# A change to a kernel

A Trainium2 kernel in raw Bass. Each change is traced through the code before it is run; then its result is given, and at the end why.

## The inputs

From the reference program:

~~~python
D_MODEL = 1024
BATCH = 1
SEQ = 256
DEPTH = 1
N_META = 16
NORM_EPS = 1e-6
HG_HEADS = 8
HG_DK = D_MODEL // HG_HEADS
HG_DV = D_MODEL // HG_HEADS
HG_WIDTH = HG_HEADS * HG_DK
HG_CHUNK = 16
MLA_HEADS = 8
QK_NOPE = 128
QK_ROPE = 64
V_HEAD = 128
Q_LORA = 256
KV_LORA = 256
ROPE_THETA = 10000.0
ATTN_BLOCK = 128
FFN_HIDDEN = ((8 * D_MODEL + 3 * 256 - 1) // (3 * 256)) * 256
IN_SIZES = (HG_WIDTH, HG_WIDTH, HG_WIDTH, HG_WIDTH,
            Q_LORA, KV_LORA, QK_ROPE,
            D_MODEL, D_MODEL)
IN_COLS = sum(IN_SIZES)
N_MIXERS = 4
N_HEADS = 16
GROUP_HEADS = N_HEADS // N_MIXERS
HEAD_DIM = D_MODEL // N_HEADS
GROUP_WIDTH = GROUP_HEADS * HEAD_DIM
MOBA_BLOCK = 256
MOBA_TOPK = 3
NSA_KV_HEADS = 1
NSA_CMP_LEN = 32
NSA_CMP_STRIDE = 16
NSA_CMP_HIDDEN = 2 * HEAD_DIM
NSA_SEL_BLOCK = 64
NSA_SEL_TOPN = 16
NSA_WINDOW = 512
DIFF_QK_DIM = HEAD_DIM // 2
SWA_KV_HEADS = 2
SWA_WINDOW = 128
D_FF = 4 * D_MODEL
CONV_WIDTH = 3
Q_BLOCK = 128
GATHER_Q_BLOCK = 32
def setup_inputs(seed=0):
    out = dict(first_inputs(seed))
    for name, value in second_inputs(seed + 1).items():
        if name != "x":
            out[name + "_2"] = value
    return out
def setup_inputs(seed=0):
    import zlib
    import numpy as np
    out = dict(_drawn_inputs(seed))
    spreads = {}
    factors = {'b_gate': 8.0,
     'lb_logits': 4.298,
     'q_a_norm_g': 8.0,
     'kv_a_norm_g': 6.545,
     'mix_post_g': 2.757,
     'ffn_pre_g': 2.751,
     'ffn_post_g': 3.948,
     'attn_pre_norm_2': 3.36,
     'attn_post_norm_2': 17.121,
     'ffn_pre_norm_2': 13.314,
     'ffn_post_norm_2': 96.056,
     'nsa_cmp_pos_k_2': 29.227,
     'nsa_cmp_b1_k_2': 200.0,
     'nsa_cmp_pos_v_2': 13.855,
     'nsa_cmp_b1_v_2': 200.0,
     'diff_lambda_q1_2': 8.0,
     'diff_lambda_k1_2': 4.932,
     'diff_lambda_q2_2': 8.0,
     'diff_lambda_k2_2': 7.206,
     'diff_subln_2': 31.865,
     'swa_sinks_2': 200.0,
     'ffn_conv_b_2': 37.917,
     'hg_norm_g': 4.969}
    for name, (base, spread) in spreads.items():
        noise = np.random.default_rng([zlib.crc32(name.encode()), seed]).standard_normal(out[name].shape)
        drawn = base * np.exp(spread * noise) if base else spread * noise
        out[name] = jnp.asarray(drawn.astype(out[name].dtype))
    for name, factor in factors.items():
        out[name] = (out[name] * factor).astype(out[name].dtype)
    return out
~~~

## The kernel

This version passes the check below. Parts that the changes do not touch are left out, as marked.

~~~python
import numpy as np
import concourse.bass as bass
from concourse import mybir
from concourse.alu_op_type import AluOpType as ALU
from contextlib import ExitStack
FP = mybir.dt.float32
FR = mybir.dt.float32r
U8 = mybir.dt.uint8
ACT = mybir.ActivationFunctionType
AX = mybir.AxisListType
D = 1024
NM = 16
T1 = 272
HID1 = 22
HID2 = 32
LAG = 3
EPS = 1e-6
NEG = -1e30
NRAW = 3
NUNIT = 4
# ... lines 21 to 27 left out
KORD2 = [0, 1, 2, 3, 6, 7, 4, 5]
def stream_blocks():
# ... lines 30 to 78 left out
    def ffn(first, up_name, up_off, down, nt):
        for i in range(nt + LAG):
            if i < nt:
                a_tile(first, 8, rng(128 * i))
                a_tile(up_name, 8, rng(up_off + 128 * i))
            if i >= LAG:
                for j in range(8):
                    b.append((down, 128 * (i - LAG), rng(128 * j)))
# ... lines 87 to 132 left out
def constants():
# ... lines 134 to 153 left out
    end = np.arange(15) * 16 + 31
# ... lines 155 to 159 left out
    lev = np.zeros((128, 5, 64), np.float32)
# ... lines 161 to 165 left out
class Tok:
    def __init__(self, eng, fn, after, sem=None, val=0):
        self.eng, self.fn, self.after = eng, fn, after
        self.sem, self.val, self.used, self.inc = sem, val, sem is not None, 16 if sem is not None else 1
        self.end = 0.0
# ... lines 171 to 179 left out
class Queues:
# ... lines 181 to 191 left out
    def op(self, eng, fn, after=(), sem=None, val=0, cost=0.0):
        t = Tok(eng, fn, flat(after) + ([self.gate.pop(eng)] if eng in self.gate else []), sem, val)
        if sem is None:
            t.end = self.clock[eng] = self.when(eng, t.after, cost)
        else:
            first = self.when("sp", t.after, 60.0)
            self.clock["dma"] = max(self.clock["dma"], first) + cost
            t.end = self.clock["dma"] + 1500.0
        self.step_end = max(self.step_end, t.end)
        for a in t.after:
            a.used = True
        self.q[eng].append(t)
        return t
    def now(self):
        return [self.q[e][-1] for e in ("pe", "act", "dve", "pool") if self.q[e]]
    def count(self):
        for e, q in self.q.items():
            n = 0
            for t in q:
                if t.inc == 1 and t.used:
                    n += 1
                    t.sem, t.val = self.sems[e], n
    def emit(self, name, eng):
        seen = {}
        for t in self.q[name]:
            need = {}
            for a in t.after:
                if a.sem.name not in need or need[a.sem.name][1] < a.val:
                    need[a.sem.name] = (a.sem, a.val)
# ... lines 221 to 225 left out
            if t.used:
                ins.then_inc(t.sem, t.inc)
class Slot:
    def __init__(self, ap):
        self.ap, self.free, self.busy = ap, [], False
class Ring:
    def __init__(self, slots):
        self.slots, self.n = slots, 0
    def idle(self):
        return sum(not s.busy for s in self.slots)
    def get(self):
        idle = [s for s in self.slots if not s.busy]
        assert idle, "every slot is taken"
        s = min(idle, key=lambda x: (max([t.end for t in x.free], default=0.0), self.slots.index(x)))
        s.busy = True
        return s
def give(s, *toks):
    s.free, s.busy = flat(toks), False
# ... lines 244 to 253 left out
def blend(Q, jobs, width, fill=()):
    jobs, fill = list(jobs), list(fill)
    live = []
    Q.beside = True
# ... lines 258 to 282 left out
    Q.beside = False
def program(nc, dr):
    ctx = ExitStack()
    with ctx:
        def sb(name, cols, dt=FP):
            return ctx.enter_context(nc.sbuf_tensor(name, [128, cols], dt))
        Q = Queues({e: ctx.enter_context(nc.semaphore("done_" + e)) for e in ("pe", "act", "dve", "pool", "sp")})
        PE, AC, DV, PO, SP = "pe", "act", "dve", "pool", "sp"
# ... lines 291 to 295 left out
        def mm(out, l, r, start, stop, after=(), skip=False):
            c = max(size(r), size(l)) / 2.4 * (1 if l.dtype == FR else 4)
            return Q.op(PE, lambda e: e.matmul(out, l, r, start=start, stop=stop, skip_group_check=skip), after, cost=c)
        def tr(out, i, after=()):
            k = i.shape[0]
            return Q.op(PE, lambda e: e.transpose(out, i, ident[0:k, 0:k]), [after, t_id], cost=109.0)
        def dcost(out, eng=DV, rate=1.04):
            return 90.0 + size(out) * (rate if eng == DV else 2.3)
        def tt(out, a, b, op, after=(), eng=DV):
            return Q.op(eng, lambda e: e.tensor_tensor(out, a, b, op), after, cost=dcost(out, eng))
        def ts(out, a, s1, s2, op0, op1=None, after=(), eng=DV):
            c = dcost(out, eng)
            if op1 is None:
                return Q.op(eng, lambda e: e.tensor_scalar(out, a, s1, None, op0), after, cost=c)
            return Q.op(eng, lambda e: e.tensor_scalar(out, a, s1, s2, op0, op1), after, cost=c)
        def stt(out, a, s, b, op0, op1, after=()):
            return Q.op(DV, lambda e: e.scalar_tensor_tensor(out, a, s, b, op0, op1), after, cost=dcost(out))
        def ttr(out, a, b, op0, op1, init, acc, after=()):
            return Q.op(DV, lambda e: e.tensor_tensor_reduce(out=out, in0=a, in1=b, scale=1.0, scalar=init,
                                                             op0=op0, op1=op1, accum_out=acc), after,
                        cost=dcost(out) + 60)
        def red(out, a, op, after=()):
            return Q.op(DV, lambda e: e.tensor_reduce(out, a, AX.X, op), after, cost=dcost(a))
        def vcp(out, a, after=()):
            return Q.op(DV, lambda e: e.tensor_copy(out, a), after, cost=dcost(out))
        def rcp(out, a, after=()):
            return Q.op(DV, lambda e: e.reciprocal(out, a), after, cost=dcost(out, rate=8.3))
        def act(out, a, f, after=(), bias=0.0, scale=1.0, acc=None):
            return Q.op(AC, lambda e: e.activation(out, a, f, bias=bias, scale=scale, accum_out=acc), after,
                        cost=(95.0 if acc is None else 280.0) + 0.833 * size(a))
        def acp(out, a, after=(), scale=1.0):
            return act(out, a, ACT.Copy if isinstance(scale, float) else ACT.Identity, after, scale=scale)
        def load(dst, src, after=(), eng=SP):
            s = ctx.enter_context(nc.semaphore(f"ld{len(loads)}"))
            loads.append(s)
            return Q.op(eng, lambda e: e.dma_start(dst, src), after, sem=s, val=16, cost=1500.0)
# ... lines 332 to 335 left out
        lev = sb("lev", 320, U8)
        sm = sb("sm", NSM)
        st = sb("st", 256)
        post = sb("post", 1024)
        X = sb("X", 2048)
        raw = [sb(f"raw{i}", SLABW) for i in range(NRAW)]
        WH = [sb(f"wh{i}", 1024, FR) for i in range(NUNIT)]
        WL = [sb(f"wl{i}", 1024, FR) for i in range(NUNIT)]
        R1 = sb("R1", 2 * 8 * T1, FR)
# ... lines 345 to 348 left out
        banks = [Slot(ctx.enter_context(nc.psum_tensor(f"pb{i}", [128, 512], FP))) for i in range(8)]
# ... lines 350 to 356 left out
        ones = C("ones")
        def fa(off, n, p=128):
            assert off + n <= NFA, (off, n)
            return FA[0:p, off:off + n]
        stn = [0]
        def stat(n=1):
            if stn[0] + n > 256:
                stn[0] = 0
            stn[0] += n
            return st[:, stn[0] - n:stn[0]]
        t_x = [load(X[:, 1024 * c:1024 * c + 1024], dr["x"][0, 128 * c:128 * c + 128, :]) for c in range(2)]
        XM = fa(0, 1024, 16)
        t_xm = load(XM, dr["meta"])
        t_id = load(cst[:, 0:128], dr["cst"][:, 0:128])
        t_sm = load(sm[:, :], dr["sm"])
        t_cst = []
        NU = 2 * NSLAB
        slab_sem = [ctx.enter_context(nc.semaphore(f"slab{i}")) for i in range(NRAW)]
        slab_tok, split_tok, unit_free = {}, {}, {}
        def load_slab(s):
# ... lines 377 to 379 left out
            dst, src = raw[s % NRAW][:, :], dr["w"][s]
            slab_tok[s] = Q.op(SP, lambda e: e.dma_start(dst, src), after,
                               sem=slab_sem[s % NRAW], val=16 * (s // NRAW + 1), cost=2900.0)
        def split(u, eng=DV):
            if u >= NU:
                return
            s, h = u // 2, u % 2
            r = raw[s % NRAW][:, 1024 * h:1024 * h + 1024]
            hi, lo = WH[u % NUNIT][:, :], WL[u % NUNIT][:, :]
            w = [slab_tok[s], unit_free.get(u - NUNIT)]
            if Q.when(AC, w, 1050.0) > Q.when(DV, w, 620.0) + 1500.0:
                a = Q.op(DV, lambda e: e.tensor_copy(hi, r), w, cost=620.0)
            else:
                a = act(hi, r, ACT.Copy, w)
            if eng == DV and Q.when(DV, [a], 1150.0) > Q.when(PO, [a], 2450.0) + (-1500.0 if Q.beside else 500.0):
                eng = PO
            b = tt(lo, r, rf(hi), ALU.subtract, [a], eng)
            split_tok[u] = [a, b]
            if h == 1:
                load_slab(s + NRAW)
        for s in range(NRAW):
# ... lines 401 to 407 stand in the diff
            u, o = i // 8, i % 8
            assert o + n <= 8
            cur[0] += n
            sl = slice(128 * o, 128 * o + 128 * n)
            return WH[u % NUNIT][:, sl], WL[u % NUNIT][:, sl], split_tok[u], (u if o + n == 8 else None)
        def done(u, tok, eng=DV):
            if u is not None:
                unit_free[u] = [tok]
                split(u + NUNIT, eng)
        def prod3(out, lh, ll, rh, rl, first, last, after, skip=False):
            mm(out, lh, rh, first, False, after, skip)
            mm(out, lh, rl, False, False, (), skip)
            return mm(out, ll, rh, False, last, (), skip)
        def gemm_a(ntiles, kt, act_h, act_l, T, ready, evac, ring):
            for n in range(ntiles):
                bk = ring.get()
                for k in range(kt):
                    wh, wl, wt, end = take()
                    t = prod3(bk.ap[:, 0:T], wh, wl, act_h(k), act_l(k), k == 0, k == kt - 1,
                              [wt, bk.free if k == 0 else None, ready(k)])
                    done(end, t)
                    if k == 3 and kt == 8:
                        yield
                evac(n, bk, t)
                yield
        def rstd(ssq, dim, after, p=128, n=1):
            v = stat(n)[0:p]
            r = stat(n)[0:p]
            a = ts(v, ssq, 1.0 / dim, EPS, ALU.mult, ALU.add, after)
            a = act(v, v, ACT.Sqrt, [a])
            return r, rcp(r, v, [a])
        def split_act(val, h, l, after, scale=1.0):
            a = acp(h, val, after, scale)
            if isinstance(scale, float) and scale == 1.0:
                b = tt(l, val, rf(h), ALU.subtract, [a])
# ... lines 443 to 501 stand in the diff
        Qr = fa(o, 2048).rearrange("p (h t) -> p h t", h=8); oQ = o; o += 2048
        SG = fa(o, 2048).rearrange("p (h t) -> p h t", h=8); o += 2048
        Vt = fa(o, 2048).rearrange("p (c n) -> p c n", c=2); oV = o; o += 2048
        AT = fa(o, 2048).rearrange("p (x t) -> p x t", x=16); oA = o; o += 2048
        Vm = fa(o, 1024, 16); o += 1024
        KT = fa(o, 1024); KmT = fa(o, 1024, 16); o += 1024
        Fm = fa(o, 128).rearrange("p (h t) -> p h t", h=8); o += 128
        Km = fa(o, 128).rearrange("p (h t) -> p h t", h=8); o += 128
        Tt = [None] + [fa(o + 2048 - (4096 >> j), 2048 >> j) for j in range(1, 8)]; o += 2048
        sgr = Ring([Slot(Tt[1][:, i * T1:(i + 1) * T1]) for i in range(3)])
        lbt = fa(o, 24); o += 24
        assert o <= NFA
        mxl, e0, e1 = lbt[:, 0:8], lbt[:, 8:16], lbt[:, 16:24]
        for e_ in (PE, AC, DV, PO):
            Q.gate[e_] = t_cst[0]
        a = tt(mxl, S_("lb0"), S_("lb1"), ALU.max, [t_sm])
        a = [tt(e0, S_("lb0"), mxl, ALU.subtract, [a]), tt(e1, S_("lb1"), mxl, ALU.subtract, [a])]
        a = act(lbt[:, 8:24], lbt[:, 8:24], ACT.Exp, a)
        a = tt(e1, e0, e1, ALU.add, [a])
        a = rcp(e1, e1, [a])
        a = tt(e0, e0, e1, ALU.mult, [a])
        t_lb = ts(e1, e0, -1.0, 1.0, ALU.mult, ALU.add, [a])
        tF, tK, tKm, tQ, tG = {}, {}, {}, {}, {}
        first_f = [u_done, Q.now()]
        def ev_f(n, bk, t):
            s = sgr.get()
            a = act(s.ap, bk.ap[:, 0:T1], ACT.Sigmoid, [t, s.free, first_f])
            give(bk, a)
            b1 = ts(Fr[:, n, :], s.ap[:, NM:T1], e1[:, n:n + 1], e0[:, n:n + 1], ALU.mult, ALU.add, [a, t_lb, first_f])
            b2 = ts(Fm[:, n, :], s.ap[:, 0:NM], e1[:, n:n + 1], e0[:, n:n + 1], ALU.mult, ALU.add)
            b3 = ts(Kr[:, n, :], Fr[:, n, :], -1.0, 1.0, ALU.mult, ALU.add, [b1])
            b4 = ts(Km[:, n, :], Fm[:, n, :], -1.0, 1.0, ALU.mult, ALU.add, [b2])
            give(s, b2)
            tF[n], tK[n], tKm[n] = b2, b3, b4
        UHk, ULk = (lambda k: UH1[:, k, :]), (lambda k: UL1[:, k, :])
        UHr, ULr = (lambda k: UH1[:, k, NM:T1]), (lambda k: UL1[:, k, NM:T1])
        ready_u = lambda k: t_u[k]
        for _ in gemm_a(8, 8, UHk, ULk, T1, ready_u, ev_f, ringA):
            pass
        tV = []
        for nh in range(2):
            bk = [ringA.get() for _ in range(3)]
            cols = [(0, 128), (16, 128), (144, 128)]
            for k in range(8):
                wh, wl, wt, end = take(4)
                for i, (c0, m) in enumerate(cols):
                    t = prod3(bk[i].ap[:, :], UH1[:, k, c0:c0 + m], UL1[:, k, c0:c0 + m], wh, wl, k == 0, k == 7,
                              [wt, bk[i].free])
                done(end, t)
            a = acp(Vm[:, 512 * nh:512 * nh + 512], bk[0].ap[0:16, :], [t, first_f])
            give(bk[0], a)
            for c in range(2):
                a = acp(Vt[:, c, 512 * nh:512 * nh + 512], bk[c + 1].ap[:, :], [t, first_f])
                give(bk[c + 1], a)
            tV.append(a)
        def ev_silu(dst, tks):
            def ev(n, bk, t):
                a = act(dst[:, n, :], bk.ap[:, 0:256], ACT.Sigmoid, [t])
                b = tt(dst[:, n, :], bk.ap[:, 0:256], dst[:, n, :], ALU.mult, [a])
# ... lines 561 to 563 left out
        for _ in gemm_a(8, 8, UHr, ULr, 256, ready_u, ev_silu(Qr, tQ), ringA):
            pass
        ringB = Ring([banks[i] for i in (4, 5, 6, 7)])
        ringA = Ring([banks[i] for i in (0, 1, 2)])
        bSSQ = banks[3]
# ... lines 569 to 581 left out
        def meta_part():
# ... lines 583 to 585 left out
            for j in range(4):
# ... lines 587 to 589 left out
                if j < 3:
                    nt = KT[:, 64 * j:64 * j + (64 >> j)]
# ... lines 592 to 617 left out
        def hgrn_group(g):
# ... lines 619 to 622 left out
            tk, tq = [tK[h] for h in hs], [tQ[h] for h in hs]
            tot, ttot = ff, [tF[h] for h in hs]
            av = AT[:, 8 * g:8 * g + 8, :]
            last = None
            for lv in range(-1, 7):
# ... lines 628 to 640 left out
                else:
# ... lines 642 to 647 left out
                    src = bk.ap[:, :].rearrange("p (x b s) -> p x b s", x=8, b=nb)
                    dst = av.rearrange("p x (b two s) -> p x b two s", two=2, s=sz)
# ... lines 650 to 655 left out
                    else:
                        for b in range(nb):
                            r0 = 2 * sz * b
# ... lines 659 to 662 left out
                last = cps
                if lv < 0:
                    tq = [tt(qf, qf, ff, ALU.mult, [w, tq, ttot])]
                else:
# ... lines 667 to 670 left out
                    tk = [tt(kv[:, :, 0, :], kv[:, :, 0, :], tv[:, :, 1:2].broadcast_to([128, nb, 1 << j]), ALU.mult, [w, ttot, tk])]
                    tq = [tt(qv[:, :, 1, :], qv[:, :, 1, :], tv[:, :, 0:1].broadcast_to([128, nb, 1 << j]), ALU.mult, [w, ttot, tq])]
                    nt = Tt[j + 1][:, (1024 >> (j + 1)) * g:(1024 >> (j + 1)) * (g + 1)]
# ... lines 674 to 697 left out
            s2 = S2[:, 512 * g:512 * g + 512].rearrange("p (h v) -> p h v", h=4)
            s1 = S1[:, 512 * g:512 * g + 512].rearrange("p (h v) -> p h v", h=4)
# ... lines 700 to 711 left out
        def hgrn_out(g):
# ... lines 713 to 717 left out
            for b in range(2):
                bk = ringB.get()
                for i in range(2):
                    h = 4 * g + 2 * b + i
                    for c in range(2):
                        dst = bk.ap[:, 256 * i + 128 * c:256 * i + 128 * c + 128]
                        mm(dst, Vt[:, c, 128 * h:128 * h + 128], AT[:, 2 * h + c, :], True, False, [bk.free, t_Q7[g], tV])
                        S = S1 if c == 0 else S2
# ... lines 726 to 728 left out
                sq = sqr
# ... lines 730 to 776 left out
        def latent_norm(src, T, n_t, gain, H, L, res):
            yield from until(lambda: len(n_t) == 2 and ringT.idle())
            s = ringT.get()
            sq = (s.ap, sq2)
# ... lines 781 to 829 left out
        ph = Q.now()
# ... lines 831 to 867 left out
        ringA = Ring([banks[i] for i in (0, 1, 2)])
        ringB = Ring([banks[i] for i in (4, 5, 6, 7, 3)])
        def kv_values():
            for nh in range(2):
                bks = [ringA.get() for _ in range(3)]
                for k in range(2):
                    wh, wl, wt, end = take(4)
# ... lines 875 to 898 left out
        def latents_out():
# ... lines 900 to 902 left out
            yield from gemm_a(8, 2, lambda k: cqh[:, k, :], lambda k: cql[:, k, :], 256, lambda k: t_cq[k],
                              ev_copy(QN, 256, tQN, ph), ringA)
            yield from gemm_a(8, 2, lambda k: cqh[:, k, :], lambda k: cql[:, k, :], 256, lambda k: t_cq[k], ev_rope,
                              ringA)
            c_dead.append(Q.q[PE][-1])
# ... lines 908 to 912 left out
        def mla_head(h):
            yield from until(lambda: c_dead and ringP.idle())
            Q.step_end = max(t.end for t in (tKN[h], tQN[h], tQP[h // 2])) + 250.0
# ... lines 916 to 918 left out
            S = sl.ap
# ... lines 920 to 922 left out
            mx, nm_, sm_, ri = stat(2), stat(2), stat(2), stat(2)
            bs = []
            for c in range(2):
# ... lines 926 to 931 left out
                b = ttr(S[:, off[c]:off[c] + nk], bk.ap[:, 0:nk], C("m1")[:, 272 - nk:272], ALU.add, ALU.max,
                        2 * NEG, mx[:, c:c + 1], [w, sl.free])
                give(bk, b)
                bs.append(b)
            b = ts(nm_, mx, -MS, None, ALU.mult, None, bs)
            yield
            es = []
            for c in range(2):
                Sc = S[:, off[c]:off[c] + w_[c]]
                es.append(act(Sc, Sc, ACT.Exp, [b], bias=nm_[:, c:c + 1], scale=MS, acc=sm_[:, c:c + 1]))
            b = rcp(ri, sm_, es)
            tp = []
            for c in range(2):
                Sc = S[:, off[c]:off[c] + w_[c]]
                tp.append(ts(Sc, Sc, ri[:, c:c + 1], None, ALU.mult, None, [b]))
# ... lines 947 to 951 left out
            tr(bk.ap[:, 0:128], S[:, 16:144], [tp[0], bk.free])
            tr(bm.ap[0:16, 0:128], S[:, 0:16], [bm.free])
            tr(bk.ap[:, 128:256], S[:, 160:288], [tp[1]])
            tr(bk.ap[:, 256:384], S[:, 288:416])
            w = tr(bm.ap[0:16, 128:256], S[:, 144:160])
            give(sl, w)
            a1 = acp(PT, bk.ap[:, 0:384], [w, pt.free])
            a2 = vcp(PTm, bm.ap[0:16, 0:256], [w, pt.free])
            give(bk, a1)
# ... lines 961 to 964 left out
            mm(bk.ap[:, 0:256], VM[:, 0, vh], PT[:, 0:256], True, False, [a1, a2, bk.free, tKN["v"]])
# ... lines 966 to 974 left out
        tYa, tMX = {}, {}
        def ev_ya(n, bk, t):
            b = stt(GA0[:, n, :], GA0[:, n, :], 1.0, bk.ap[:, 0:256], ALU.add, ALU.mult, [t, tGate[n]])
            give(bk, b)
            tYa[n] = b
        def ev_yb(n, bk, t):
            g = GA1[:, n, :]
            b = stt(g, g, 1.0, bk.ap[:, 0:256], ALU.add, ALU.mult, [t, tGate[8 + n]])
            give(bk, b)
            b = tt(g, g, GA0[:, n, :], ALU.add, [b, tYa[n]])
            tMX[n] = split_act(g, MXh[:, n, :], MXl[:, n, :], [b, ga_dead], 0.5)
        def ya():
# ... lines 987 to 992 stand in the diff
            ks = list(ks)
            last = kt - 1 if last is None else last
            got = [[take(4), take(4)] for _ in ks]
            t = [None, None]
            for c in range(2):
                for k, g in zip(ks, got):
                    for h in range(2):
                        wh, wl, wt, end = g[h]
                        t[c] = prod3(ACC[c][h].ap[:, :], H(k)[:, 128 * c:128 * c + 128], L(k)[:, 128 * c:128 * c + 128],
                                     wh, wl, k == first, k == last, [wt, rdy(k), ACC[c][h].free if k == first else None])
            return t, [g[1][3] for g in got]
        ACC = [[banks[4], banks[5]], [banks[6], banks[7]]]
        ringA = Ring([banks[i] for i in (0, 1, 2, 3)])
        def out_head(H, L, rdy, kord):
            for k in range(4):
                while not rdy(kord[k]):
                    yield "wait"
# ... lines 1010 to 1037 stand in the diff
            scr = Ring([Slot((fa(4096 + 512 * i, 256), fa(4096 + 512 * i + 256, 256))) for i in range(4)])
            for s in hid.slots + scr.slots:
                s.free = ph
            made = {}
            for i in range(nt):
                if True:
                    pair = []
                    gen = gemm_a(2, 8, lambda k: U2h[:, k, :], lambda k: U2l[:, k, :], 256, lambda k: t_u2[k],
                                 lambda n, bk, t: pair.append((bk, t)), ringA)
                    for _ in gen:
                        pass
                    s = scr.get()
                    hs = hid.get()
                    (bg, tg), (bu, tu) = pair
                    b = hidden(i, bg, tg, bu, tu, s)
                    give(s, b)
                    x = split_act(s.ap[1], hs.ap[0], hs.ap[1], [b, hs.free])
                    give(s, x)
                    made[i] = (hs, x)
                if i >= LAG:
                    k = i - LAG
                    t, ends = gemm_b(ACC, [k], nt, lambda k: made[k][0].ap[0], lambda k: made[k][0].ap[1],
                                     lambda k: [made[k][1]])
# ... lines 1061 to 1072 stand in the diff
            b = tt(s.ap[1], s.ap[0], bu.ap[:, 0:256], ALU.mult, [a, tu])
            give(bu, b)
            return b
        t_x2 = ffn(HID1, t_u2, hidden1, "ffn_post")
        t_u2 = norm2("attn_pre", t_x2)
        ph = Q.now()
        o = 0
        mq = fa(o, 512).rearrange("p (n t) -> p n t", n=2); o += 512
        mk = fa(o, 512).rearrange("p (n t) -> p n t", n=2); o += 512
        TM1 = fa(o, 1024).rearrange("p (c n) -> p c n", c=2); o += 1024
        TM2 = fa(o, 768).rearrange("p (c n) -> p c n", c=2); o += 768
        nkc = fa(o, 256); o += 256
        nq = fa(o, 512).rearrange("p (n t) -> p n t", n=2); o += 512
# ... lines 1086 to 1105 left out
        ringP = Ring([Slot(fa(oS + 384 * i, 384)) for i in range(7)])
        ringPT = Ring([Slot(fa(oPT + 384 * i, 384)) for i in range(5)])
        for s in ringP.slots + ringPT.slots:
            s.free = ph
        MIh = R3[:, 0:2048].rearrange("p (k t) -> p k t", k=8)
        MIl = R3[:, 2048:4096].rearrange("p (k t) -> p k t", k=8)
        tk = {}
        def tiles(names):
            def ev(n, bk, t):
                name, dst = names[n]
                a = acp(dst, bk.ap[:, 0:256], [t, ph])
                give(bk, a)
                tk[name] = a
            return gemm_a(len(names), 8, lambda k: U2h[:, k, :], lambda k: U2l[:, k, :], 256, lambda k: t_u2[k], ev, ringA)
        tBI = {}
        def biases(m, dst, base, scale, after):
            r = []
            for h in range(4):
                r.append(ts(dst[:, 256 * h:256 * h + 256], base, SLOPES[m + 4 * h] / scale, None, ALU.mult, None,
                            after, eng=PO))
            tBI[m] = r
        biases(0, BI, C("dmc"), 0.125, ph)
        biases(1, BI2, C("dmc"), 0.125, ph)
        biases(3, BI3, C("dms"), 0.125, ph)
        t_win = [Q.op(PO, lambda e, x=x: e.memset(x, 0.0), [ph], cost=700.0) for x in wins]
        mapped = {}
        def have(*keys):
            yield from until(lambda: all(k in tk for k in keys))
            Q.step_end = max(tk[k].end for k in keys) + 250.0
            yield
        def proj_a():
            yield from tiles([("mq0", mq[:, 0, :]), ("mq1", mq[:, 1, :]), ("mk0", mk[:, 0, :]), ("mk1", mk[:, 1, :])])
            bk = [ringA.get() for _ in range(2)]
            for k in range(8):
                wh, wl, wt, end = take(4)
                for c in range(2):
                    t = prod3(bk[c].ap[:, :], U2h[:, k, 128 * c:128 * c + 128], U2l[:, k, 128 * c:128 * c + 128],
                              wh, wl, k == 0, k == 7, [wt, bk[c].free])
                done(end, t)
                if k % 2:
                    yield
            for c in range(2):
                a = acp(TM1[:, c, :], bk[c].ap[:, :], [t])
                give(bk[c], a)
            tk["tm1"] = a
            yield
        def proj_b():
            yield from tiles([("nkc", nkc), ("nq0", nq[:, 0, :]), ("nq1", nq[:, 1, :]), ("nks", nks)])
            bk = [ringA.get() for _ in range(3)]
            for k in range(8):
                wh, wl, wt, end = take(4)
# ... lines 1157 to 1176 left out
        ringA = Ring([banks[i] for i in (0, 1, 2)])
# ... lines 1178 to 1180 left out
        def maps(S, q, k, bias, scale, after, free, tbias, sink=None, mark=None):
# ... lines 1182 to 1201 left out
            for c in range(2):
                es.append(act(S[:, cols[c]], S[:, cols[c]], ACT.Exp, [b], bias=nm_[:, c:c + 1], scale=scale,
                              acc=sm_[:, c:c + 1]))
# ... lines 1205 to 1222 left out
        def pv(pt, V, after):
            yield from until(ringB.idle)
            PT = pt.ap
# ... lines 1226 to 1404 left out
        w1_free = {}
        w1sem = [ctx.enter_context(nc.semaphore(f"w1_{i}")) for i in range(2)]
        def load_w1(q):
            dst, src = w1b[q % 2], dr["w1"][q]
            w1_tok[q] = Q.op(PO, lambda e: e.dma_start(dst, src), [w1_free.get(q - 2), w1_start],
                             sem=w1sem[q % 2], val=16 * (q // 2 + 1), cost=1500.0)
        w1_start = ph
# ... lines 1412 to 1414 left out
        DS = float(32 ** -0.5)
        def lam_part():
# ... lines 1417 to 1419 left out
            b = tt(v, lv[:, :, 0, :], lv[:, :, 1, :], ALU.mult, [ph])
            b = red(lamt[:, 64:66], v, ALU.add, [b])
            a = act(lamt[:, 66:68], lamt[:, 64:66], ACT.Exp, [b])
            b = tt(lamt[:, 68:69], lamt[:, 67:68], lamt[:, 66:67], ALU.subtract, [a])
            tk["lam"] = ts(lamt[:, 69:70], lamt[:, 68:69], -LINIT, None, ALU.add, None, [b])
        LINIT = 0.8 - 0.6 * 1.0
        nlam = lamt[:, 69:70]
        tD = {}
        def diff_head(h):
# ... lines 1429 to 1432 left out
            tb = ts(bias, C("dmc"), SLOPES[2 + 4 * h] / DS, None, ALU.mult, None, [mapped[h], tBI[0]], eng=PO)
# ... lines 1434 to 1436 left out
            aft = [tk[f"d{n}"], tk[f"d{2 + n}"]]
            S, Z = sl.ap, slz.ap
            e1_, s1 = yield from maps(S, dqk[b0:b0 + 32, n, :], dqk[b0:b0 + 32, 2 + n, :], bias, DS, aft,
                                      sl.free, tb)
            yield
            e2_, s2 = yield from maps(Z, dqk[b0 + 32:b0 + 64, n, :], dqk[b0 + 32:b0 + 64, 2 + n, :], bias, DS, aft,
                                      slz.free, tb)
            yield
            r1, r2 = stat(2), stat(2)
            b1 = rcp(r1, s1, [e1_])
            b2 = rcp(r2, s2, [e2_])
            b2 = ts(r2, r2, nlam, None, ALU.mult, None, [b2, tk["lam"]])
            b1 = [ts(S[:, cols[c]], S[:, cols[c]], r1[:, c:c + 1], None, ALU.mult, None, [b1]) for c in range(2)]
            tp = [stt(S[:, cols[c]], Z[:, cols[c]], r2[:, c:c + 1], S[:, cols[c]], ALU.mult, ALU.add, [b1[c], b2])
# ... lines 1451 to 1455 left out
            bk, w = yield from pv(pt, [TM1[:, c, 256 + 64 * h:320 + 64 * h] for c in range(2)], [a, tk["tm1"]])
            yield
            ys = []
            for c in range(2):
                ys.append(act(OM2[:, c, 64 * gh:64 * gh + 64], bk.ap[:, 64 * c:64 * c + 64], ACT.Square, [w, ph],
                              acc=dnr[:, 2 * h + c:2 * h + c + 1]))
            for c in range(2):
                b2 = stt(OM2[:, c, 64 * gh:64 * gh + 64], bk.ap[:, 64 * c:64 * c + 64], 1.0 - LINIT, S_("subln"),
                         ALU.mult, ALU.mult, [ys])
            give(bk, b2)
            tD[h] = [ys, b2]
# ... lines 1467 to 1469 left out
        def diff_norm():
            b = ts(dnr[:, 8:16], dnr[:, 0:8], 1.0 / 64, EPS, ALU.mult, ALU.add, [tD[h] for h in range(4)])
            a = act(dnr[:, 8:16], dnr[:, 8:16], ACT.Sqrt, [b])
            b = rcp(dnr[:, 8:16], dnr[:, 8:16], [a])
            for h in range(4):
                for c in range(2):
                    o_ = OM2[:, c, 64 * (8 + h):64 * (8 + h) + 64]
                    b2 = ts(o_, o_, dnr[:, 8 + 2 * h + c:9 + 2 * h + c], None, ALU.mult, None, [b])
                tO2[8 + h] = b2
            yield
            for kt in (4, 5):
                yield from until(ringB.idle)
                to_features(kt)
        dnr = lamt[:, 70:86]
        mia = (lambda k: MIh[:, k, :], lambda k: MIl[:, k, :], lambda k: tMI.get(k))
        def out2():
            nonlocal ACC, ringA
            b3 = banks[3]
            while b3.busy:
                yield "wait"
            ringB.slots.remove(b3)
            for b in banks[0:4]:
# ... lines 1492 to 1502 stand in the diff
            g = bg.ap
            c = s.ap[0]
            b = ts(c, g[:, 0:256], cw[:, 2, i:i + 1], sc("conv_b", i), ALU.mult, ALU.add, [tg, s.free])
            b = stt(c[:, 1:256], g[:, 0:255], cw[:, 1, i:i + 1], c[:, 1:256], ALU.mult, ALU.add, [b])
            b = stt(c[:, 2:256], g[:, 0:254], cw[:, 0, i:i + 1], c[:, 2:256], ALU.mult, ALU.add, [b])
            give(bg, b)
            a = act(c, c, ACT.Gelu_apprx_tanh, [b])
# ... lines 1510 to 1527 stand in the diff
        @block.scalar
        def _(e):
            Q.emit("act", e)
        @block.vector
        def _(e):
            Q.emit("dve", e)
        @block.gpsimd
        def _(e):
            Q.emit("pool", e)
def kernel(**inputs):
    import concourse.bacc as bacc
    from concourse.bass_utils import run_bass_kernel_spmd as run
    I = {k: np.asarray(v) for k, v in inputs.items()}
# ... lines 1541 to 1544 left out
    for i, (n, r, cols) in enumerate(BLOCKS):
# ... lines 1546 to 1550 left out
    def colv(v, n):
        return np.reshape(v, (n, 128)).T
    put("mix_pre", colv(I["mix_pre_g"], 8))
# ... lines 1554 to 1565 left out
    put("cmp_pos", I["nsa_cmp_pos_k_2"][0].T, slice(0, 64))
    put("cmp_pos", I["nsa_cmp_pos_v_2"][0].T, slice(64, 128))
# ... lines 1568 to 1574 left out
    for q in range(4):
        for half, n in enumerate(("nsa_cmp_w1_k_2", "nsa_cmp_w1_v_2")):
            w1[q, 64 * half:64 * half + 64] = I[n][0][8 * q:8 * q + 8].transpose(1, 0, 2).reshape(64, 1024)
    cst, lev = constants()
    arrays = {"x": I["x"], "meta": I["meta_tokens"], "cst": cst, "lev": lev, "sm": sm, "w": W, "w1": w1}
    for n, k in (("mix_post", "mix_post_g"), ("ffn_post", "ffn_post_g"), ("attn_post", "attn_post_norm_2"),
                 ("ffn_post2", "ffn_post_norm_2")):
        arrays[n] = np.ascontiguousarray(np.broadcast_to(I[k][0][None], (128, D)))
    nc = bacc.Bacc("TRN2", target_bir_lowering=False, num_devices=1)
    dr, sent = {}, {}
    for n, a in arrays.items():
        a = np.ascontiguousarray(a)
        sent["in_" + n] = a
        dr[n] = nc.dram_tensor("in_" + n, a.shape, mybir.dt.from_np(a.dtype), kind="ExternalInput").ap()
    dr["out"] = nc.dram_tensor("out_0", (1, 256, D), FP, kind="ExternalOutput").ap()
    program(nc, dr)
    r = run(nc, [sent], core_ids=[0])
    return r.results[0]["out_0"]
~~~

## The check

Each version is built for the chip and then run in the instruction-level simulator with its race detector on. The run must end, and the outputs must be finite and agree with the reference within bounds. A version can fail by a data race, a semaphore race, a deadlock, NaN or inf, wrong values, a read of memory that it has not written, or a refusal by the build. The simulator fills memory that was never written with NaN and refuses most reads of bytes that still belong to an earlier tile. The race detector takes semaphore waits and drains, with what follows from them, as order. Queue order serves between TensorE's matmuls and transposes, except in the row-tile case below; on another engine it does not order a compute instruction's write after an earlier compute instruction's read, whatever the distance. It also counts as data races, when nothing orders them, two engines on one PSUM bank and 32-partition quadrant, reads included; two matmuls from different row tiles of one tiling mode into one bank and quadrant; and two Pool instructions in which different Q7 cores both read or both write the same 16 partitions, the cores being counted from each operand's start partition. A wait on an engine's compute instruction covers its earlier compute instructions. Most reads of SBUF or PSUM bytes last written under another tensor's name are refused, padding included.

## Change 1, to the kernel above

~~~diff
--- before.py
+++ after.py
@@ -401,7 +401,6 @@
             load_slab(s)
         t_cst.append(load(cst[:, 128:NCO], dr["cst"][:, 128:NCO]))
         t_lev = load(fa(5120, 320), dr["lev"])
-        t_lev = Q.op(PO, lambda e: e.tensor_copy(lev[:, :], fa(5120, 320)), [t_lev])
         cur = [0]
         def take(n=1):
             i = cur[0]
@@ -443,59 +442,73 @@
             else:
                 b = stt(l, val, scale, rf(h), ALU.mult, ALU.subtract, [a])
             return a, b
-        def prenorm(tiles, gain, UH, UL, T, xn, ring):
-            nt = []
-            for (x, c0, p, (ss, rdy)), y in zip(tiles, xn):
-                r, b = rstd(ss, D, [rdy], p)
-                nt.append([acp(y[:, 0:512], x[:, 0:512], [b], r),
-                           ts(y[:, 512:1024], x[:, 512:1024], r, None, ALU.mult, None, [b])])
+        def xnorm(x, y, p, ss, rdy):
+            r, b = rstd(ss, D, [rdy], p)
+            return [acp(y[:, 0:512], x[:, 0:512], [b], r),
+                    ts(y[:, 512:1024], x[:, 512:1024], r, None, ALU.mult, None, [b])]
+        def prenorm(tiles, gain, UH, UL, T):
+            bks = [ringAll.get() for _ in range(8)]
+            for y, c0, p, rdy in tiles[:-1]:
+                for k, bk in enumerate(bks):
+                    tr(bk.ap[:, c0:c0 + p], y[:, 128 * k:128 * k + 128], [rdy[k // 4], bk.free])
+            y, c0, p, rdy = tiles[-1]
             out = []
-            for k in range(8):
-                bk = ring.get()
-                for i, ((x, c0, p, rdy), y) in enumerate(zip(tiles, xn)):
-                    t = tr(bk.ap[:, c0:c0 + p], y[:, 128 * k:128 * k + 128],
-                           [nt[i][k // 4], bk.free if i == 0 else None])
+            for k, bk in enumerate(bks):
+                t = tr(bk.ap[:, c0:c0 + p], y[:, 128 * k:128 * k + 128], [rdy[k // 4]])
                 a, b = split_act(bk.ap[:, 0:T], UH(k), UL(k), [t, t_sm], sc(gain, k))
                 give(bk, b)
                 out.append([a, b])
             return out
-        def postnorm(c, banks_c, t_acc, gtok, free):
+        def post_a(c, banks_c, t_acc, gtok, free):
             y = [fa(1024 * c, 512), fa(1024 * c + 512, 512)]
             s2 = stat(2)
-            a0 = act(y[0], banks_c[0].ap[:, :], ACT.Square, [t_acc, free], acc=s2[:, 0:1])
-            a1 = act(y[1], banks_c[1].ap[:, :], ACT.Square, [], acc=s2[:, 1:2])
-            s1, q2, q1 = stat(), stat(2), stat()
-            b = tt(s1, s2[:, 0:1], s2[:, 1:2], ALU.add, [a0, a1])
+            a = [act(fa(6144, 512), banks_c[h].ap[:, :], ACT.Square, [t_acc, free], acc=s2[:, h:h + 1])
+                 for h in range(2)]
+            z = []
+            for h in range(2):
+                z.append(tt(y[h], banks_c[h].ap[:, :], post[:, 512 * h:512 * h + 512], ALU.mult,
+                            [t_acc, free, gtok]))
+                give(banks_c[h], a[h], z[h])
+            s1 = stat()
+            b = tt(s1, s2[:, 0:1], s2[:, 1:2], ALU.add, a)
             r, b = rstd(s1, D, [b])
-            sq = []
-            for h in range(2):
-                b1 = stt(y[h], banks_c[h].ap[:, :], r, post[:, 512 * h:512 * h + 512], ALU.mult, ALU.mult,
-                         [b, gtok])
-                give(banks_c[h], b1)
-                xs = X[:, 1024 * c + 512 * h:1024 * c + 512 * h + 512]
-                b2 = tt(xs, y[h], xs, ALU.add, [b1], PO if h == 0 else DV)
-                sq.append([b2, act(y[h], xs, ACT.Square, [b2], acc=q2[:, h:h + 1])])
-            b = tt(q1, q2[:, 0:1], q2[:, 1:2], ALU.add, [sq[0][1], sq[1][1]])
-            return q1, [b, sq]
+            return y, z, r, b
+        def post_b(c, y, z, r, b, last=False):
+            q2, q1 = stat(2), stat()
+            xs = [X[:, 1024 * c + 512 * h:1024 * c + 512 * h + 512] for h in range(2)]
+            t = [stt(xs[h], y[h], r, xs[h], ALU.mult, ALU.add, [z[h], b]) for h in range(2)]
+            if last:
+                return t
+            sq = [act(fa(6144, 512), xs[h], ACT.Square, [t[h]], acc=q2[:, h:h + 1]) for h in range(2)]
+            return q1, [tt(q1, q2[:, 0:1], q2[:, 1:2], ALU.add, sq)]
         def set_sqrt():
             v = stat()
-            act(v, ones[:, 0:1], ACT.Sqrt)
+            b = Q.op(DV, lambda e: e.memset(v, 1.0), cost=70.0)
+            act(v, v, ACT.Sqrt, [b])
         def sumsq(x, y, p, rdy):
             ss = stat()[0:p]
             return ss, [act(y, x, ACT.Square, [rdy], acc=ss)]
+        ringAll = Ring(banks)
         ringA = Ring(banks)
         UH1 = R1[:, 0:8 * T1].rearrange("p (k t) -> p k t", k=8)
         UL1 = R1[:, 8 * T1:16 * T1].rearrange("p (k t) -> p k t", k=8)
         x0, x1 = X[:, 0:1024], X[:, 1024:2048]
         xn = [fa(1024, 1024, 16), fa(2048, 1024), fa(3072, 1024)]
-        sx0 = sumsq(x0, xn[1], 128, t_x[0])
-        sx1 = sumsq(x1, xn[2], 128, t_x[1])
+        set_sqrt()
+        n0 = xnorm(x0, xn[1], 128, *sumsq(x0, xn[1], 128, t_x[0]))
+        sx1 = stat()
+        t_s1 = ttr(xn[2], x1, x1, ALU.mult, ALU.add, 0.0, sx1, [t_x[1]])
         sxm = sumsq(XM, xn[0], 16, t_xm)
-        t_u = prenorm([(x0, 16, 128, sx0), (x1, 144, 128, sx1), (XM, 0, 16, sxm)], "mix_pre",
-                      lambda k: UH1[:, k, :], lambda k: UL1[:, k, :], T1, [xn[1], xn[2], xn[0]], ringA)
+        n1 = xnorm(x1, xn[2], 128, sx1, t_s1)
+        nm = xnorm(XM, xn[0], 16, *sxm)
+        for u in range(2):
+            split(u, PO)
+        t_u = prenorm([(xn[1], 16, 128, n0), (xn[2], 144, 128, n1), (xn[0], 0, 16, nm)], "mix_pre",
+                      lambda k: UH1[:, k, :], lambda k: UL1[:, k, :], T1)
         u_done = t_u
-        for u in range(NUNIT):
+        for u in range(2, NUNIT):
             split(u)
+        t_lev = Q.op(PO, lambda e: e.tensor_copy(lev[:, :], fa(5120, 320)), [t_lev])
         o = 0
         Fr = fa(o, 2048).rearrange("p (h t) -> p h t", h=8); oF = o; o += 2048
         Kr = fa(o, 2048).rearrange("p (h t) -> p h t", h=8); oK = o; o += 2048
@@ -987,6 +1000,7 @@
             yield from gemm_a(8, 8, lambda k: OHh[:, k, :], lambda k: OHl[:, k, :], 256, lambda k: tOH[k], ev_ya, ringA)
         blend(Q, [hgrn_norm()] + [mla_head(h) for h in range(8)], 5, [latents_out(), gates(GA1, 8, ph), ya()])
         ga_dead = Q.now()
+        g_mix = load(post[:, :], dr["mix_post"], ga_dead)
         for _ in gemm_a(8, 8, lambda k: OMh[:, k, :], lambda k: OMl[:, k, :], 256, lambda k: tOM[k], ev_yb, ringA):
             pass
         def gemm_b(ACC, ks, kt, H, L, rdy, first=0, last=None):
@@ -1010,28 +1024,42 @@
                 t, ends = gemm_b(ACC, [kord[k]], 8, H, L, rdy, kord[0], kord[7])
                 done(ends[0], t)
                 yield
-        def out_tail(H, L, rdy, gname, kord):
-            g = load(post[:, :], dr[gname], [Q.now()])
-            fr = Q.now()
+        def tail(ks, kt, H, L, rdy, g, fr, first, last, final=False):
+            ks = list(ks)
+            got = [[take(4), take(4)] for _ in ks]
+            t, end = [None, None], {}
+            for c in range(2):
+                for k, gt in zip(ks, got):
+                    for h in range(2):
+                        wh, wl, wt, _ = gt[h]
+                        t[c] = prod3(ACC[c][h].ap[:, :], H(k)[:, 128 * c:128 * c + 128], L(k)[:, 128 * c:128 * c + 128],
+                                     wh, wl, k == first, k == last, [wt, rdy(k)])
+                    end[k] = t[c]
+            units = [(gt[1][3], end[k]) for k, gt in zip(ks, got)]
+            r0 = post_b(0, *post_a(0, ACC[0], t[0], g, fr), final)
+            for u in units[:-2]:
+                done(*u, PO)
+            p = post_a(1, ACC[1], t[1], g, fr)
+            for u in units[-2:]:
+                done(*u, PO)
+            return [r0, post_b(1, *p, final)]
+        def out_tail(H, L, rdy, g, kord):
             set_sqrt()
-            t, ends = gemm_b(ACC, kord[4:8], 8, H, L, rdy, kord[0], kord[7])
-            r = [postnorm(0, ACC[0], t[0], g, fr), postnorm(1, ACC[1], t[1], g, fr)]
-            for u in ends:
-                done(u, t[1], PO)
-            return r
+            return tail(kord[4:8], 8, H, L, rdy, g, Q.now(), kord[0], kord[7])
         mxa = (lambda k: MXh[:, k, :], lambda k: MXl[:, k, :], lambda k: tMX.get(k))
         KORD1 = list(range(8))
         for _ in out_head(*mxa, KORD1):
             pass
-        t_h = out_tail(*mxa, "mix_post", KORD1)
+        t_h = out_tail(*mxa, g_mix, KORD1)
         U2h = R2[:, 0:2048].rearrange("p (k t) -> p k t", k=8)
         U2l = R2[:, 2048:4096].rearrange("p (k t) -> p k t", k=8)
         def norm2(gain, xr):
-            return prenorm([(x0, 0, 128, xr[0]), (x1, 128, 128, xr[1])], gain,
-                           lambda k: U2h[:, k, :], lambda k: U2l[:, k, :], 256,
-                           [fa(2048, 1024), fa(3072, 1024)], ringA)
+            y = [fa(2048, 1024), fa(3072, 1024)]
+            n = [xnorm(x, y[c], 128, *xr[c]) for c, x in enumerate((x0, x1))]
+            return prenorm([(y[0], 0, 128, n[0]), (y[1], 128, 128, n[1])], gain,
+                           lambda k: U2h[:, k, :], lambda k: U2l[:, k, :], 256)
         t_u2 = norm2("ffn_pre", t_h)
-        def ffn(nt, t_u2, hidden, gname):
+        def ffn(nt, t_u2, hidden, gname, final=False):
             g = load(post[:, :], dr[gname], [Q.now()])
             ph = Q.now()
             hid = Ring([Slot((R3[:, 512 * i:512 * i + 256], R3[:, 512 * i + 256:512 * i + 512])) for i in range(8)])
@@ -1061,12 +1089,8 @@
                     give(made[k][0], t)
                     done(ends[0], t)
             set_sqrt()
-            t, ends = gemm_b(ACC, range(nt - LAG, nt), nt, lambda k: made[k][0].ap[0], lambda k: made[k][0].ap[1],
-                             lambda k: [made[k][1]])
-            r = [postnorm(0, ACC[0], t[0], g, ph), postnorm(1, ACC[1], t[1], g, ph)]
-            for u in ends:
-                done(u, t[1], PO)
-            return r
+            return tail(range(nt - LAG, nt), nt, lambda k: made[k][0].ap[0], lambda k: made[k][0].ap[1],
+                        lambda k: [made[k][1]], g, ph, 0, nt - 1, final)
         def hidden1(i, bg, tg, bu, tu, s):
             a = act(s.ap[0], bg.ap[:, 0:256], ACT.Silu, [tg, s.free])
             give(bg, a)
@@ -1492,11 +1516,12 @@
                 assert not b.busy
             ACC = [[banks[0], banks[1]], [banks[2], banks[3]]]
             ringA = Ring([banks[i] for i in (4, 5, 6, 7)])
+            tk["post"] = load(post[:, :], dr["attn_post"], [w1_free[2]])
             yield from out_head(*mia, KORD2)
         lam_part()
         blend(Q, [moba_head(h) for h in range(4)] + [nsa_cmp()] + [nsa_head(h) for h in range(4)]
               + [x for h in range(4) for x in (diff_head(h), swa_head(h))], 6, [proj_a(), proj_b(), proj_c(), out2()])
-        t_h = out_tail(*mia, "attn_post", KORD2)
+        t_h = out_tail(*mia, tk["post"], KORD2)
         t_u2 = norm2("ffn_pre2", t_h)
         cw = S_("conv_w").rearrange("p (i n) -> p i n", i=3)
         def hidden2(i, bg, tg, bu, tu, s):
@@ -1510,18 +1535,21 @@
             b = tt(s.ap[1], c, bu.ap[:, 0:256], ALU.mult, [a, tu])
             give(bu, b)
             return b
-        t_x3 = ffn(HID2, t_u2, hidden2, "ffn_post2")
+        t_x3 = ffn(HID2, t_u2, hidden2, "ffn_post2", True)
         s_out = ctx.enter_context(nc.semaphore("s_out"))
         for c in range(2):
-            dst, src = dr["out"][0, 128 * c:128 * c + 128, :], X[:, 1024 * c:1024 * c + 1024]
-            Q.op(SP, lambda e, dst=dst, src=src: e.dma_start(dst, src), [t_x3[c][1]], sem=s_out, val=16 * c + 16)
+            for h in range(2):
+                dst = dr["out"][0, 128 * c:128 * c + 128, 512 * h:512 * h + 512]
+                src = X[:, 1024 * c + 512 * h:1024 * c + 512 * h + 512]
+                Q.op(SP, lambda e, dst=dst, src=src: e.dma_start(dst, src), [t_x3[c][h]], sem=s_out,
+                     val=16 * (2 * c + h) + 16)
         assert cur[0] == len(BLOCKS), (cur[0], len(BLOCKS))
         Q.count()
         block = ctx.enter_context(nc.Block())
         @block.sync
         def _(e):
             Q.emit("sp", e)
-            e.wait_ge(s_out, 32)
+            e.wait_ge(s_out, 64)
         @block.tensor
         def _(e):
             Q.emit("pe", e)
~~~

### Trace

1. Hunks in order.
- H1: the Pool copy into `lev` leaves the load block.
- H2: `xnorm` split out; `prenorm` takes all 8 banks from `ringAll`; `postnorm` becomes `post_a`/`post_b` with scratch `fa(6144, 512)`; `set_sqrt` memsets a `stat()` column; `sx1` through `ttr`; `split(0..1, PO)` earlier; the `lev` copy re-queued after the splits.
- H3: `g_mix` loads `post` behind `ga_dead`.
- H4: new `tail`, new `norm2`.
- H5: `ffn` calls `tail`.
- H6: `attn_post` load moves into `out2`, behind `w1_free[2]`.
- H7: four output DMAs, `s_out` to 64.

2. Two ScalarE writes of one scratch in `post_a`. `a = [act(fa(6144, 512), banks_c[h].ap[:, :], ACT.Square, [t_acc, free], acc=s2[:, h:h + 1]) for h in range(2)]`. Trip h=0 writes FA columns 6144..6655, and trip h=1 writes the same columns. Both wait on `t_acc` (PE) and `free`, a `Q.now()` taken before `tail`. `a[1]` has no wait on `a[0]`. The old code wrote `y[0]` and `y[1]`, which are disjoint. Is a same-engine write after write ordered? The detector takes waits and drains as order, grants queue order to TensorE only, and spells out write after read for other engines. The Trainium skill page "ScalarE: Activation LUTs" says consecutive ACTIVATEs overlap by about 93 ns, so the second starts before the first ends. No printed wait joins the pair. This candidate stays open.

3. The same scratch in `post_b` and the c=1 trip. `sq[0]` waits on `t[0]` (DVE), which waits on `b` from `rstd`, which follows `tt(s1, ..., a)`. So `sq[0]` is ordered after both `a`. `sq[1]` waits on `t[1]` only, and `t[1]` does not depend on `sq[0]`: a second unordered write pair on 6144..6655. In `post_a(1)`, `a[0]` waits on `t[1]` (PE) and `fr`, not on c=0's `sq[1]`, giving a third pair.

4. PSUM readers in `post_a`. ScalarE reads `banks_c[h].ap[:, :]` after `[t_acc, free]`. VectorE runs `tt(y[h], banks_c[h].ap[:, :], post[...], ALU.mult, [t_acc, free, gtok])`. At the first call, c=0, `ACC[0] = [banks[4], banks[5]]`. For h=0, ACT `a[0]` and DVE `z[0]` both read bank 4 on all 128 partitions. For h=1, `a[1]` and `z[1]` both read bank 5. Does anything put `z[h]` after `a[h]`?
- `t_acc` is a PE token.
- `free` is the last op of each engine before `tail`; its ACT member is the `set_sqrt` activation, earlier than `a[0]`.
- `gtok` is `g_mix`, a DMA that waited on `ga_dead`, earlier still.
- The DVE op before `z[0]` is the `set_sqrt` memset, which has no waits.
The reverse order fails too: `a[h]` names no DVE token later than `fr`. The removed `stt(y[h], banks_c[h]...)` waited on `[b, gtok]`, where `b` came through `rstd` from `[a0, a1]`. That wait left with the block. The Trainium skill page "PSUM — Partial Sum Buffer" states that ScalarE and VectorE reading one bank and quadrant together raise a collision, and the check counts it as a race with reads included. Both engines are released by the same PE token `t[0]`. This is a data race independent of schedule, and it repeats on banks 6 and 7 for c=1 and in every later `tail`.

5. Opening `set_sqrt`. `memset(v, 1.0)` runs on DVE, then `act(v, v, ACT.Sqrt, [b])` waits on it. `v` is `st[:, 0:1]`, written before its read. Later calls reuse ring columns after a wrap at 256; the earlier readers of those columns lie partly in omitted lines.

6. Startup norms.
- `sumsq(x0, xn[1], ...)` writes `xn[1]` on ACT. The writes in `xnorm` wait on `b`, which descends from that op through `rstd(ss, D, [rdy], p)`.
- `ttr(xn[2], x1, x1, ...)` runs on DVE with SBUF operands at partition 0 and waits on `t_x[1]`. `rstd` gets `[t_s1]`, so `sx1` is read after its write, and both halves of `xn[2]` are rewritten after it.
- `nm` covers 16 partitions: `ss` and `r` are `[0:16]`, matching `XM`.
Every read here names its writer.

7. `prenorm` with eight banks. `Ring(banks)` shares Slot objects with `ringA`, all idle at the start.
- Columns: 16..143 (x0), 144..271 (x1), 0..15 (meta). Together they cover 0..271 = T1.
- The last tile's `tr` omits `bk.free`, but earlier PE ops on that bank waited on it, and PE ops are queue-ordered.
- `split_act` waits on `t`, which covers the earlier transposes. `b` waits on `a`, so ACT and DVE take the bank in turn, and `give(bk, b)` covers both.
- In `norm2`, the four `ACC` banks carry `free = (a[h], z[h])` from `give`, so the transposes wait for both readers.
Closed by `bk.free`.

8. Early splits and the `lev` copy. `split(0, PO)` and `split(1, PO)` wait on `slab_tok[0]`, and u=1 issues `load_slab(3)`, whose wait list is in omitted lines 377 to 379. The `lev` copy reads `fa(5120, 320)` after its load. Later writers of that range, `Qr` at 4096..6143, lost no printed wait, but the copy now sits after `split(2)` and `split(3)`. `first_f = [u_done, Q.now()]` is taken afterwards and includes the last Pool op, which is this copy. `ev_f` waits on `first_f` on ACT and DVE, and the `Qr` writes come later on those engines, so they inherit the order.

9. `tail` units. Each k takes two `take(4)` from one 8-block unit. `end[k]` is overwritten in the c=1 pass, so it holds the last matmul that reads that unit. With four ks, `units[:-2]` releases two and `units[-2:]` two. With LAG=3 in `ffn`, the counts are one and two. `done` hands `end[k]` to `unit_free`, which `split` waits on. No k equals `first` here (4..7 against 0; 19..21 and 29..31 against 0), so dropping `ACC.free` loses nothing.

10. Moved `post` loads. `g_mix` is the first write of `post` in the printed code. For `attn_post`, the earlier readers in the printed code include the DVE `z` ops of the `ffn_post` tail, and the only wait is `w1_free[2]`, which is set in omitted lines. Whether it exists by then and follows those reads is not shown.

11. Output. With `final`, `post_b` returns `t`, so `t_x3[c][h]` is the `stt` writing that half of `X`. Four DMAs add 16 each: 4 × 16 = 64, matching `wait_ge(s_out, 64)`. No wait is placed on an intermediate value.

12. Weighing. Steps 5 to 9 and 11 close on printed waits, and step 10 rests on omitted lines. The first call of `post_a`, in the `mix_post` tail, carries the bank conflict of step 4: ACT and DVE read banks 4 and 5 with no wait between them on any schedule. The scratch write pairs of steps 2 and 3 fall in the same class at the same place. Both precede H6's load in execution. The forecast is a data race at `post_a(0, ACC[0], ...)`.

Verdict before the run: it fails with a data race (chance of passing: 4 in 100).

### Result

The version failed with a data race.

~~~text
PsumBankConflict: PSUM bank conflict (core 0): DVE READ(pb4) and the earlier Activation READ(pb4) both use PSUM bank 4, partitions 0-31, and nothing orders them: the earlier instruction is Activation instruction #245 and engine DVE is only synchronized with Activation instructions through #244.
Prior Instruction I-8144 : ACT Activation wait:S[done_act]>=243 out=[dt.float32@FA_set+6144:[[19104, 128], [1, 512]], dt.float32@st_set+75:[[256, 128], [1, 1]]] in=[dt.float32@pb4_set:[[512, 128], [1, 512]], 0, 1, 0] func=ActivationFunctionType.Square  update:S[done_act]++1
Current Instruction I-9804 : DVE TensorTensor wait:S[ld7]>=16 out=[dt.float32@FA_set:[[19104, 128], [1, 512]]] in=[dt.float32@pb4_set:[[512, 128], [1, 512]], dt.float32@post_set:[[1024, 128], [1, 512]]] op=AluOpType.mult  update:S[done_dve]++1
~~~

## Trying a fix

Step 4 found it: the earlier Activation READ(pb4), #245, is `a[0]`, and I-9804 is `z[0]`, synchronized only through #244. Each `z[h]` must wait on `a[h]`. Steps 2 and 3's unordered scratch writes also get separate columns for each `c` and `h`.

~~~diff
--- before.py
+++ after.py
@@ -463,10 +463,10 @@
             y = [fa(1024 * c, 512), fa(1024 * c + 512, 512)]
             s2 = stat(2)
-            a = [act(fa(6144, 512), banks_c[h].ap[:, :], ACT.Square, [t_acc, free], acc=s2[:, h:h + 1])
+            a = [act(fa(6144 + 1024 * c + 512 * h, 512), banks_c[h].ap[:, :], ACT.Square, [t_acc, free], acc=s2[:, h:h + 1])
                  for h in range(2)]
             z = []
             for h in range(2):
                 z.append(tt(y[h], banks_c[h].ap[:, :], post[:, 512 * h:512 * h + 512], ALU.mult,
-                            [t_acc, free, gtok]))
+                            [a[h], free, gtok]))
                 give(banks_c[h], a[h], z[h])
             s1 = stat()
@@ -480,5 +480,5 @@
             if last:
                 return t
-            sq = [act(fa(6144, 512), xs[h], ACT.Square, [t[h]], acc=q2[:, h:h + 1]) for h in range(2)]
+            sq = [act(fa(6144 + 1024 * c + 512 * h, 512), xs[h], ACT.Square, [t[h]], acc=q2[:, h:h + 1]) for h in range(2)]
             return q1, [tt(q1, q2[:, 0:1], q2[:, 1:2], ALU.add, sq)]
         def set_sqrt():
~~~

Each `z[h]` now starts after `a[h]`, so the banks have one reader at a time in every tail. No cycle arises, since `a[h]` needs no `z`. Scratch grows to columns 6144..8191, inside the row of 19104, and `free` covers earlier users. The moved `attn_post` load behind `w1_free[2]` and recycled `stat()` columns rest on left-out lines and remain the main risk. Chance of passing: 82 in 100.

The patched version passed the check.

The run confirms that `a[h]` in `z[h]`'s wait list, with the wider scratch, clears the check; the patched version was not run on a chip. The fault is cured: each bank's readers take turns. The overlap of `a[h]` with `z[h]` on one bank is given up, and 1536 more scratch columns are used. The new wait was not run without the scratch hunks, so the run does not show their need; that columns 6656..8191 are free rests partly on left-out lines.

## Why change 1 failed

The rule stands in the check and in the Trainium skill page "PSUM — Partial Sum Buffer": two engines may not access one bank and quadrant together, even for reads. In the passing kernel the `stt` on the bank waited on `b`, which descends from `[a0, a1]`.

A chip is exposed too: by that page, reads that overlap raise `PSUM_COLLISION` with status 1004 and mostly return wrong data.

The trace in hindsight. Step 4 decided it, with both readers and the lost wait `[b, gtok]`. Step 12 overstates when it says that steps 5 to 9 close on printed waits: step 5 leaves readers of the `stat()` columns, and step 8 the wait list of `load_slab(3)`, to omitted lines.

The shared `fa(6144, 512)` writes of steps 2 and 3 stay unsettled, and step 12 puts them in the same class without proof. The patched version separates them by `c` and `h`, and no run tried the new wait without that.

Steps 5, 8 and 10 leaned on left-out lines. The patched version changes none of that code, and the simulator raises no fault there, the `attn_post` load behind `w1_free[2]` included.

To carry over. When a VectorE read of a PSUM bank is moved ahead of the statistic chain that used to order it after a ScalarE read of that bank, check that a wait, direct or through a chain of waits, still orders one reader after the other. A shared wait on the matmul does not order them.
